# A change to a kernel

A Trainium2 kernel in raw Bass. Each change is traced through the code before it is run; then its result is given, and at the end why.

## The inputs

From the reference program:

~~~python
D_MODEL = 1024
BATCH = 1
SEQ = 1024
DEPTH = 1
DEC_BATCH = 8
DEC_SEQ = 8
PAST_LEN = 2048
PAGE_SIZE = 128
GLA_HEADS = 4
GLA_DK = 128
GLA_DV = 256
GLA_RANK = 16
GLA_TAU = 16.0
GLA_CHUNK = 64
SWA_HEADS = 16
SWA_KV_HEADS = 2
SWA_GROUP = SWA_HEADS // SWA_KV_HEADS
SWA_HEAD_DIM = 64
WINDOW = 128
SWA_BLOCK = WINDOW
PEER_HEADS = 8
PEER_NKEYS = 128
PEER_N_EXPERTS = PEER_NKEYS * PEER_NKEYS
PEER_QDIM = 256
PEER_HALF = PEER_QDIM // 2
PEER_TOPK = 16
PEER_BLOCK = 256
EPS = 1e-6
GLA_QK = GLA_HEADS * GLA_DK
GLA_V = GLA_HEADS * GLA_DV
SWA_Q = SWA_HEADS * SWA_HEAD_DIM
SWA_KV = SWA_KV_HEADS * SWA_HEAD_DIM
IN_SIZES = (GLA_QK, GLA_QK, GLA_V, GLA_V, GLA_RANK, SWA_Q, SWA_KV, SWA_KV, D_MODEL, D_MODEL)
IN_WIDTH = sum(IN_SIZES)
kernel_name = "gla_swa_sink_peer_hybrid_step"
_drawn_inputs = setup_inputs
def setup_inputs(seed: int = 0) -> dict:
    key = jax.random.key(seed)
    ks = jax.random.split(key, 24)
    f32 = jnp.float32
    nrm = lambda k, shp, s: jax.random.normal(k, shp, f32) * s
    win_buf = min(WINDOW, PAST_LEN)
    return {
        "x_prompt": nrm(ks[0], (BATCH, SEQ, D_MODEL), 1.0),
        "x_sample": nrm(ks[1], (DEC_BATCH, DEC_SEQ, D_MODEL), 1.0),
        "cache_win_k": nrm(ks[2], (DEPTH, DEC_BATCH, win_buf, SWA_KV_HEADS, SWA_HEAD_DIM), 1.0),
        "cache_win_v": nrm(ks[3], (DEPTH, DEC_BATCH, win_buf, SWA_KV_HEADS, SWA_HEAD_DIM), 1.0),
        "state_gla": nrm(ks[4], (DEPTH, DEC_BATCH, GLA_HEADS, GLA_DK, GLA_DV), 1.0),
        "norm_mix": 1.0 + nrm(ks[5], (DEPTH, D_MODEL), 0.02),
        "w_in": nrm(ks[6], (DEPTH, D_MODEL, IN_WIDTH), D_MODEL ** -0.5),
        "gla_w_decay": nrm(ks[7], (DEPTH, GLA_RANK, GLA_QK), GLA_RANK ** -0.5),
        "gla_b_decay": nrm(ks[8], (DEPTH, GLA_QK), 0.1),
        "gla_norm": 1.0 + nrm(ks[9], (DEPTH, GLA_DV), 0.02),
        "swa_sinks": nrm(ks[10], (DEPTH, SWA_HEADS), 0.5),
        "w_branch_a": nrm(ks[11], (DEPTH, GLA_V, D_MODEL), GLA_V ** -0.5),
        "w_branch_b": nrm(ks[12], (DEPTH, SWA_Q, D_MODEL), SWA_Q ** -0.5),
        "w_out": nrm(ks[13], (DEPTH, D_MODEL, D_MODEL), D_MODEL ** -0.5),
        "norm_ffn": 1.0 + nrm(ks[14], (DEPTH, D_MODEL), 0.02),
        "peer_w_q": nrm(ks[15], (DEPTH, D_MODEL, PEER_HEADS * PEER_QDIM), D_MODEL ** -0.5),
        "peer_keys1": nrm(ks[16], (DEPTH, PEER_HEADS, PEER_NKEYS, PEER_HALF), PEER_HALF ** -0.5),
        "peer_keys2": nrm(ks[17], (DEPTH, PEER_HEADS, PEER_NKEYS, PEER_HALF), PEER_HALF ** -0.5),
        "peer_u": nrm(ks[18], (DEPTH, PEER_N_EXPERTS, D_MODEL), D_MODEL ** -0.5),
        "peer_v": nrm(ks[19], (DEPTH, PEER_N_EXPERTS, D_MODEL), PEER_HEADS ** -0.5),
        "norm_final": 1.0 + nrm(ks[20], (D_MODEL,), 0.02),
    }
def setup_inputs(seed=0):
    import zlib
    import numpy as np
    out = dict(_drawn_inputs(seed))
    spreads = {}
    factors = {'gla_norm': 3.549, 'swa_sinks': 8.0, 'norm_final': 8.688, 'norm_ffn': 3.212}
    for name, (base, spread) in spreads.items():
        noise = np.random.default_rng([zlib.crc32(name.encode()), seed]).standard_normal(out[name].shape)
        drawn = base * np.exp(spread * noise) if base else spread * noise
        out[name] = __import__('jax').numpy.asarray(drawn.astype(out[name].dtype))
    for name, factor in factors.items():
        out[name] = (out[name] * factor).astype(out[name].dtype)
    return out
~~~

## The kernel

This version passes the check below. Parts that the changes do not touch are left out, as marked.

~~~python
import math
from contextlib import ExitStack
import concourse.bass as bass
from concourse import mybir
F32 = mybir.dt.float32
F32R = mybir.dt.float32r
U32 = mybir.dt.uint32
ALU = mybir.AluOpType
ACT = mybir.ActivationFunctionType
AX_X = mybir.AxisListType.X
P = 128
D = 1024
KT = D // P
SEQ = 1024
SEQS = 8
STEPS = 8
NSAMP = SEQS * STEPS
TOK = SEQ + NSAMP
TILES = SEQ // P
BANK = 512
GLA_HEADS, DK, DV, RANK = 4, 128, 256, 16
# ... lines 22 to 25 left out
SWA_HEADS, KV_HEADS, HD, WINDOW = 16, 2, 64, 128
GROUP = SWA_HEADS // KV_HEADS
MASKED = -1e30
HEADS, NKEYS, HALF, TOPK = 8, 128, 128, 16
# ... lines 30 to 32 left out
def wait(eng, sem, value):
    if not isinstance(value, int) or value > 0:
        eng.wait_ge(sem, value)
class Chain:
    def __init__(self, eng, sem):
        self.eng, self.sem, self.n = eng, sem, 0
# ... lines 39 to 53 left out
WIDTH = 2 * P
SMALL = RANK + 2 * KV_HEADS * HD
KV = KV_HEADS * HD
# ... lines 57 to 63 stand in the diff
BLOCK = 3 * P
class Span:
    def __init__(self, first, count, before, base, stretch):
        self.first, self.count = first, count
        self.n = count * P
        self.blocks = self.n // BLOCK
        self.index = before.index + 1 if before else 0
        self.item0 = before.item0 + before.items if before else 0
        self.tiles0 = before.tiles0 + before.count if before else 0
        self.blocks0 = before.blocks0 + before.blocks if before else 0
        self.base, self.stretch = base, stretch
        self.chunk_item, x = [0], 12.0
        self.item_x, self.item_us = [], []
# ... lines 77 to 83 left out
        self.decay_x = x + 2.0
        for kind in KINDS:
# ... lines 86 to 93 left out
    def at(self, x):
        return self.base + self.stretch * x
    def end(self):
        return self.at(self.end_x + 4.0)
    def low_items(self):
        return range(self.count + self.blocks, self.count + 2 * self.blocks)
    def items_until(self, kind):
        return self.chunk_item[len(KINDS) - KINDS[::-1].index(kind) + 1]
    def last_item(self, c):
        return self.item0 + self.chunk_item[c + 1] - 1
def merged(*streams):
    waiting = []
    for n, stream in enumerate(streams):
        place = next(stream, None)
        if place is not None:
            waiting.append((place, n, stream))
    while waiting:
        first = min(waiting, key=lambda item: item[:2])
        waiting.remove(first)
        place = next(first[2], None)
        if place is not None:
            waiting.append((max(place, first[0]), first[1], first[2]))
GROUP_TILES = 3
FEED_TILES = ((0,), (1, 2), (3, 4, 5), (6, 7, 8))
# ... lines 118 to 121 left out
MIX_US = 80.0
SAMPLE_US = 150.0
# ... lines 124 to 132 stand in the diff
    U_RING, V_RING = 8, 8
    RING = 3
    BR_PIECES, WO_PIECES, WQ_PIECES = KT, D // WIDTH, HEADS
    PIECES = BR_PIECES + WO_PIECES + WQ_PIECES
    x_dram, u_dram, v_dram, y_dram = i_("x"), i_("u"), i_("v"), o_["y"]
    with ExitStack() as ctx:
        def sb(name, shape, dt=F32):
            return ctx.enter_context(nc.sbuf_tensor(name, shape, dt))
# ... lines 141 to 145 left out
        S = sb("S", [P, GLA_HEADS, DV])
        g_final = sb("e_g_final", [P, D])
        def shared(fill):
            room = Room()
# ... lines 150 to 166 stand in the diff
                r.w, r.wl = [], []
                for part in range(2):
                    with nc.sbuf_tensor(f"{tag}w{part}", [P, KT * SMALL], F32) as raw:
# ... lines 170 to 176 stand in the diff
        top_idx = sb("e_top_idx", [P, 2, TOPK], U32)
        top_idxf = sb("e_top_idxf", [P, 2, TOPK])
# ... lines 179 to 197 left out
        stat = sb("e_stat", [P, 8])
        xn0 = sb("e_xn0", [P, D])
        def first_fill(r, sb):
# ... lines 201 to 210 left out
            r.keys = sb("a_keys", [P, 2 * HEADS, NKEYS])
        A = shared(first_fill)
        xn = [xn0, sb("e_xn1", [P, D])]
        zw = sb("e_zw", [P, 2, QUAD, 32 * LANE + 31])
        hy = sb("e_hy", [P, D])
        yo = sb("e_yo", [P, D])
        v_ring = sb("e_v_rows", [P, V_RING, D])
        with nc.sbuf_tensor("m_low", [P, HOLD_AT], F32):
# ... lines 219 to 230 stand in the diff
            r.kk = sb("kk", [P, KV_HEADS, 2, P])
            r.vv = sb("vv", [P, 2, KV])
# ... lines 233 to 237 left out
            r.qt = sb("qt", [P, 2, P])
# ... lines 239 to 279 left out
            r.pT = sb("n_pT", [P, SEQS, P])
            r.pT_new = sb("n_pT_new", [STEPS, SEQS, P])
# ... lines 282 to 287 stand in the diff
            r.gates = sb("f_gates", [P, 2, 2, BLOCK])
            r.xn = sb("f_xn", [P, 2, D])
# ... lines 290 to 296 stand in the diff
        A.oaT, A.obT = M.oaT, M.obT
        X = pb("X", [P, D])
# ... lines 299 to 326 left out
        m_done = sem("j_m_done")
        staged = sem("j_staged")
        stored = [sem(f"j_stored{s}") for s in range(3)]
        z_done = sem("j_z_done")
# ... lines 331 to 340 stand in the diff
        gate_ready = sem("m_gate_ready")
        s_done = sem("m_s_done")
# ... lines 343 to 349 left out
        rel_ready = sem("m_rel_ready")
        ex_done = sem("m_ex_done")
        kq_ready = sem("m_kq_ready")
        sc_done = sem("m_sc_done")
        kpT_ready = sem("m_kpT_ready")
        scm_ready = sem("m_scm_ready")
        su_done = sem("m_su_done")
# ... lines 357 to 458 left out
            return q_at(g, HEADS, 0) + 14.0
        def feed_of(t):
# ... lines 461 to 467 stand in the diff
            if t == 0:
                feed_at[0] = (max(place, early.end()) + 2.0, 0.95)
        feed_at[1] = (max(place, feed_at[0][0] + feed_us(0) * feed_at[0][1]) + 4.0, 1.05)
        place = feed_at[1][0] + (feed_us(1) + 6.0) * feed_at[1][1]
        for g in range(2, FEEDS):
            stretch = (1.05, 1.25)[g - 2]
            spans.append(Span(GROUP_TILES * (g - 1), GROUP_TILES, spans[-1], place, stretch))
            place = spans[-1].end() + 8.0
            for t in MIX_PHASES[g - 1]:
                mix_at[t] = (place, stretch)
                place += MIX_US * stretch
            if g == FEEDS - 1:
                sample_at = (place + 16.0, stretch)
# ... lines 481 to 487 stand in the diff
        def mix(t, x):
            base, stretch = mix_at[t]
            return base + stretch * x
        def sample(x):
            base, stretch = sample_at
            return base + stretch * x
# ... lines 494 to 500 left out
        for g in range(1, FEEDS):
            first = (FEED_TILES[g][0] * HEADS - 2) * TOPK
# ... lines 503 to 505 left out
        def at(t, h=0, k=0.0):
            if t < LAST:
                return at_slot((t * HEADS + h) * TOPK + k)
            if t == LAST:
                return at_slot(LAST * P + (h * (TOPK // 2) + k) * 1.5)
            return at_slot(LAST * P + P * 0.75 + (h * TOPK + k) * 0.5)
# ... lines 512 to 526 left out
        def held(g, kind, i):
            return kind in TOKEN_KINDS and g.first + i < LAST
        def held_by(t, kind):
            span = spans[t // GROUP_TILES]
            return span.item0 + span.items_until(kind)
# ... lines 532 to 537 stand in the diff
            return early_ps if g.index == 0 else late_ps
        def chunk_view(buffer, c):
            width = SMALL if c == 0 else WIDTH
# ... lines 541 to 543 left out
        def x_at(g, i):
            return g.at(1.0 + 4.0 * i)
        def project_rows(sp, g, r):
            yield g.at(0.0)
            if g.index:
                after_feed(sp, g.index)
            sp.dma_start(r.g_mix[:, :], i_("g_mix").to_broadcast([P, D])).then_inc(j_consts, 16)
            sp.dma_start(r.w_decay[:, :], i_("w_decay")).then_inc(j_consts, 16)
            sp.dma_start(r.b_decay[:, :], i_("b_decay")).then_inc(j_consts, 16)
            for i in range(g.count):
                yield x_at(g, i - 2) + 4.5
                n = g.tiles0 + i
                wait(sp, j_turned, 2 * (n - 1))
                row = (g.first + i) * P
                sp.dma_start(r.x[:, i % 2, :], x_dram[row:row + P, :]).then_inc(x_in[i % 2], 16)
        def project_weights(sp, g, r):
            for c in range(CHUNKS):
                yield g.at(0.5) if c < 2 else g.at(g.item_x[g.chunk_item[c - 1] - 1] + 4.5)
                q = CHUNKS * g.index + c
                if c < 2 and g.index:
                    after_feed(sp, g.index)
                if c >= 2:
                    sp.wait_ge(m_done, g.last_item(c - 2) + 1)
                if c == 0:
                    sp.dma_start(r.w[q % 2][:, :], i_("w_small").rearrange("p k n -> p (k n)")).then_inc(w_in[q % 2], 16)
                else:
                    sp.dma_start(r.w[q % 2][:, 0:KT * WIDTH], i_("w_big")[c - 1]).then_inc(w_in[q % 2], 16)
        def project_out(sp, g, r):
            def put(n, dst, src):
                item = g.item0 + n
                sp.wait_ge(staged, item + 1)
                sp.dma_start(dst, src).then_inc(stored[item % 3], 16)
            def out_at(n):
                return g.at(g.item_x[n] + g.item_us[n] + 2.0)
            def stage(n, width):
                return r.stage[:, (g.item0 + n) % 3, 0:width]
            n = 0
            for i in range(g.count):
                yield out_at(n)
                row = (g.first + i) * P
                put(n, z_kv[row:row + P, :], stage(n, 2 * KV))
                n += 1
            for b in range(g.blocks):
                yield out_at(n)
                col = g.first * P + b * BLOCK
                put(n, z_kT[:, col:col + BLOCK], stage(n, BLOCK))
                n += 1
            n += g.blocks
            for c, kind in enumerate(KINDS):
                nth = c - KINDS.index(kind)
                if kind in TOKEN_KINDS:
                    col = TOKEN_KINDS[kind] + nth * WIDTH
                    for i in range(g.count):
                        yield out_at(n)
                        row = (g.first + i) * P
                        if not held(g, kind, i):
                            put(n, z_tok[row:row + P, col:col + WIDTH], stage(n, WIDTH))
                        n += 1
                else:
# ... lines 603 to 624 stand in the diff
                yield x_at(g, i) + 0.5
                act.wait_ge(x_in[i % 2], 16 * (x_loads(g, i) + 1))
                act.activation(r.junk[:, :], r.x[:, i % 2, :], ACT.Square, accum_out=r.stat[:, i, 0:1]).then_inc(j_sq, 1)
                yield x_at(g, i) + 1.5
                act.wait_ge(j_rt_in, n + 1)
                act.activation(r.stat[:, i, 2:3], r.stat[:, i, 1:2], ACT.Sqrt).then_inc(j_rt, 1)
        def x_loads(g, i):
            return i // 2 + sum((span.count + 1 - i % 2) // 2 for span in spans[:g.index])
# ... lines 633 to 658 left out
        def project_take(act, g, r):
            def take_at(n):
                return g.at(g.item_x[n] + g.item_us[n] + 0.5)
            def take(n, width, func, scale=1.0):
                item = g.item0 + n
                act.wait_ge(m_done, item + 1)
                wait(act, stored[item % 3], 16 * stores_before(item))
                act.activation(r.stage[:, item % 3, 0:width], ps_of(g)[item % 3][:, 0:width], func, scale=scale).then_inc(staged, 1)
# ... lines 667 to 675 left out
            for b in range(g.blocks):
                yield take_at(n)
                item = g.item0 + n
                act.wait_ge(m_done, item + 1)
                act.activation(r.low[:, b * BLOCK:(b + 1) * BLOCK], ps_of(g)[item % 3][0:RANK, 0:BLOCK], ACT.Copy).then_inc(staged, 1)
                n += 1
            for c, kind in enumerate(KINDS):
                func = {"gg": ACT.Silu, "ga": ACT.Sigmoid, "gb": ACT.Sigmoid}.get(kind, ACT.Copy)
                nth = c - KINDS.index(kind)
                for i in range(g.count if kind in TOKEN_KINDS else 2 * g.blocks):
                    yield take_at(n)
                    if held(g, kind, i):
                        item = g.item0 + n
# ... lines 689 to 703 stand in the diff
                act.wait_ge(abs_done, 3 * head + 2)
                act.activation(r.la, r.la, ACT.Ln, bias=1.0).then_inc(abs_done, 1)
        def project_norm_dve(dve, chain, g, r):
            for i in range(g.count):
# ... lines 708 to 710 left out
                dve.tensor_scalar(r.stat[:, i, 1:2], r.stat[:, i, 0:1], 1.0 / D, EPS, ALU.mult, ALU.add).then_inc(j_rt_in, 1)
# ... lines 712 to 714 left out
                if i == 0:
                    dve.wait_ge(j_consts, 48 * (g.index + 1))
                dve.scalar_tensor_tensor(out=r.x[:, i % 2, :], in0=r.x[:, i % 2, :], scalar=r.stat[:, i, 3:4],
                                         in1=r.g_mix[:, :], op0=ALU.mult, op1=ALU.mult).then_inc(j_xn, 1)
        def project_low_rows(dve, g, r):
            for i in range(g.count):
                n = g.tiles0 + i
                for c in range(2):
                    yield turn_at(g, i) + 1.5 + 0.8 * c
                    dve.wait_ge(xh_ready, 2 * n + c + 1)
                    cols = slice(i * P, (i + 1) * P)
# ... lines 726 to 735 left out
        def project_decay_dve(dve, chain, g, r):
            for j in range(GLA_HEADS):
                head = GLA_HEADS * g.index + j
                yield decay_at(g, j) + 1.5
                dve.wait_ge(j_consts, 48 * (g.index + 1))
                wait(dve, b_ready, head)
                for b in range(g.blocks):
                    dve.wait_ge(z_done, GLA_HEADS * g.blocks0 + g.blocks * j + b + 1)
                    dve.tensor_scalar(r.z[:, b * BLOCK:(b + 1) * BLOCK], z_ps[b][:, 0:BLOCK], r.b_decay[:, j:j + 1], None,
                                      ALU.add).then_inc(z_taken, 1)
                yield decay_at(g, j) + 6.0 * g.blocks * g.stretch
                dve.wait_ge(abs_done, 3 * (head + 1))
                chain.link(dve.scalar_tensor_tensor(out=r.z, in0=r.z, scalar=0.0, in1=r.la, op0=ALU.min, op1=ALU.subtract))
                yield decay_at(g, j) + 7.0 * g.blocks * g.stretch
                for i in range(g.count):
                    cols = slice(i * P, (i + 1) * P)
# ... lines 752 to 758 stand in the diff
                yield turn_at(g, i)
                pe.wait_ge(j_xn, n + 1)
# ... lines 761 to 766 left out
        def project_products(pe, g, r):
            def product(n, c, width, lhs, rhs, first, last_of_chunk):
                item, q = g.item0 + n, CHUNKS * g.index + c
                wait(pe, staged, item - 2)
                out = ps_of(g)[item % 3][:, 0:width]
                for k in range(KT):
# ... lines 773 to 777 left out
                    if k == KT - 1:
                        last.then_inc(m_done, 1)
# ... lines 780 to 813 left out
        def project_decay(pe, g, r):
            for j in range(GLA_HEADS):
                yield decay_at(g, j)
                pe.wait_ge(staged, g.item0 + g.count + 2 * g.blocks)
                pe.wait_ge(j_consts, 48 * (g.index + 1))
                pe.wait_ge(xl_ready, 2 * (g.tiles0 + g.count))
                for b in range(g.blocks):
                    done = GLA_HEADS * g.blocks0 + g.blocks * j + b
                    if j:
# ... lines 823 to 834 stand in the diff
            sp.dma_start(M.sq[:, :, :], z_feat[8:16, :, t * P:(t + 1) * P].rearrange("h p n -> p h n")).then_inc(swa_in, 16)
            for half in range(2):
# ... lines 837 to 843 left out
        def mix_phase(t):
            return [n for n, tiles in enumerate(MIX_PHASES) if t in tiles][0]
        def mix_first(t):
            return t == MIX_PHASES[mix_phase(t)][0]
        def mix_last(t):
            return t == MIX_PHASES[mix_phase(t)][-1]
        def mix_loads(sp, t):
            if mix_first(t):
# ... lines 852 to 861 stand in the diff
                sp.dma_start(M.sinks[:, :], i_("sinks").to_broadcast([P, SWA_HEADS])).then_inc(m_consts, 16)
# ... lines 863 to 870 stand in the diff
                load_values(sp, t + 1)
        def group_place(t):
            g = feed_of(t)
            i = t - FEED_TILES[g][0]
            return g, i, slice(i * P, (i + 1) * P)
        def mix_out(sp, t):
# ... lines 877 to 881 left out
            sp.dma_start(ob_cols[t].rearrange("p (k n) -> p k n", k=KT), M.obT[:, t % GROUP_TILES, :, :]).then_inc(ob_stored, 16)
        def mix_copies(sp):
            yield mix(MIX_PHASES[-1][0], 30.0)
            for dst, src in ((o_["pk"], z_kv[SEQ - WINDOW:SEQ, 0:KV]), (o_["pv"], z_kv[SEQ - WINDOW:SEQ, KV:2 * KV])):
                sp.dma_start(dst, src).then_inc(out_copied, 16)
            for dst, src, new in ((o_["sk"], i_("cache_k_rows"), 0), (o_["sv"], i_("cache_v_rows"), KV)):
                sp.dma_start(dst[:, 0:WINDOW - STEPS, :], src[:, STEPS:WINDOW, :]).then_inc(out_copied, 16)
                sp.dma_start(dst[:, WINDOW - STEPS:WINDOW, :],
                             z_kv[SEQ:TOK, new:new + KV].rearrange("(b s) c -> b s c", s=STEPS)).then_inc(out_copied, 16)
            yield mix(TILES - 1, 68.0)
            sp.wait_ge(S_ready, GLA_HEADS * TILES)
            sp.dma_start(o_["ps"].rearrange("h d e -> d h e"), S[:, :, :]).then_inc(out_copied, 16)
        def score_pair(i, j):
            return (X, O)[i % 2][:, j * BANK:j * BANK + 2 * P]
        def update(h):
            return U[:, (h % 2) * DV:(h % 2 + 1) * DV]
# ... lines 898 to 904 stand in the diff
            if h == 0 and t:
                oa_left(act, t)
            for j in range(SUBS):
                ref = M.b[:, s, h, j * SUB + SUB // 2:j * SUB + SUB // 2 + 1]
                act.activation(M.rel[:, h % 2, j, :], M.b[:, s, h, :], ACT.Exp, bias=ref, scale=-1.0)
            act.activation(M.qt[:, h % 2, :], M.qt[:, h % 2, :], ACT.Exp)
            act.activation(M.eb[:, h % 2, :], M.b[:, s, h, :], ACT.Exp)
            act.activation(M.kp[:, h % 2, :], M.b[:, s, h, :], ACT.Exp, bias=M.b[:, s, h, P - 1:P], scale=-1.0).then_inc(ex_done, 1)
        def norm_squares(act, r, t, n):
            for h in range(GLA_HEADS):
                if h == 0:
                    act.wait_ge(o_done, GLA_HEADS * (t + 1))
                act.activation(r.oa[0:n, h * DV:(h + 1) * DV], O[0:n, h * DV:(h + 1) * DV], ACT.Square,
                               accum_out=r.stat[0:n, 0, h:h + 1]).then_inc(m_sq, 1)
        def norm_root(act, r, t, n):
            act.wait_ge(m_rt_in, t + 1)
            act.activation(r.stat[0:n, 2, :], r.stat[0:n, 1, :], ACT.Sqrt).then_inc(m_rt, 1)
        def mix_act(act, t):
# ... lines 923 to 931 left out
            for h in range(GLA_HEADS):
                yield mix(t, (34.5, 42.3, 53.5, 60.0)[h])
                act.wait_ge(sc_done, GLA_HEADS * t + h + 1)
                wait(act, su_done, GLA_HEADS * t + h - 1)
# ... lines 936 to 962 left out
        def mix_turn_act(act, t):
            g, i, cols = group_place(t)
# ... lines 965 to 969 left out
        def mix_turn(pe, t):
            g, i, cols = group_place(t)
# ... lines 972 to 978 left out
        def oa_left(eng, t):
            g, i, cols = group_place(t - 1)
            if kept(g):
                eng.wait_ge(oa_turned, 2 * t)
# ... lines 983 to 999 stand in the diff
            wait(dve, o_done, i - 1)
            chain.step(dve.scalar_tensor_tensor(out=M.qt[:, h % 2, :], in0=M.qt[:, h % 2, :], scalar=EXP_CLAMP,
                                                in1=M.q[:, s, h, :], op0=ALU.min, op1=ALU.mult))
            chain.step(dve.tensor_tensor(M.qb[:, h % 2, :], M.q[:, s, h, :], M.eb[:, h % 2, :], ALU.mult))
            dve.tensor_tensor(M.kp[:, h % 2, :], M.k[:, s, h, :], M.kp[:, h % 2, :], ALU.mult).then_inc(kq_ready, 1)
        def masked(dve, t, h):
            i = GLA_HEADS * t + h
            dve.wait_ge(sc_done, i + 1)
            dve.tensor_tensor(M.scm[:, h % 2, :], X[:, h * P:(h + 1) * P], M.causal[:, :], ALU.mult).then_inc(scm_ready, 1)
        def advance(dve, t, h):
            i = GLA_HEADS * t + h
            dve.wait_ge(su_done, i + 1)
            dve.scalar_tensor_tensor(out=S[:, h, :], in0=S[:, h, :], scalar=M.eb[:, h % 2, P - 1:P],
                                     in1=update(h), op0=ALU.mult, op1=ALU.add).then_inc(S_ready, 1)
        def gate_of(r, t):
            return r.gate if t == TILES else hold[:, 1, t % GROUP_TILES, :]
        def gate_norm(dve, r, t, n):
            gate = gate_of(r, t)
            if t < TILES:
                dve.wait_ge(staged, held_by(t, "gg"))
            else:
                dve.wait_ge(vgate_in, 16)
            dve.tensor_tensor(gate[0:n, :].rearrange("p (h e) -> p h e", h=GLA_HEADS),
                              gate[0:n, :].rearrange("p (h e) -> p h e", h=GLA_HEADS),
                              r.gn[0:n, :].unsqueeze(1).to_broadcast([n, GLA_HEADS, DV]), ALU.mult).then_inc(gate_ready, 1)
        def norm_mean(dve, r, t, n):
            dve.wait_ge(m_sq, GLA_HEADS * (t + 1))
            dve.tensor_scalar(r.stat[0:n, 1, :], r.stat[0:n, 0, :], 1.0 / DV, EPS, ALU.mult, ALU.add).then_inc(m_rt_in, 1)
        def norm_out(dve, chain, r, t, n):
# ... lines 1029 to 1031 left out
            for h in range(GLA_HEADS):
                cols = slice(h * DV, (h + 1) * DV)
# ... lines 1034 to 1116 left out
        def gla_update(pe, t, h):
# ... lines 1118 to 1123 left out
            pe.matmul(update(h), M.kpT[:, h % 2, :], hold[:, 0, t % GROUP_TILES, h * DV:(h + 1) * DV], start=True, stop=True).then_inc(su_done, 1)
        def mix_pe(pe, t):
            for i in range(SWA_HEADS // 2):
# ... lines 1127 to 1136 left out
                for j in range(2):
                    half = j * HD
                    last = pe.matmul(score_pair(i, j), M.sq[half:half + HD, i, :],
                                     M.kk[half:half + HD, 2 * i // GROUP, :, :].rearrange("d a n -> d (a n)"),
                                     start=True, stop=True)
                last.then_inc(s_done, 1)
# ... lines 1143 to 1149 stand in the diff
                yield mix(t, (32.0, 41.0, 53.4, 59.6)[h])
                gla_out(pe, t, h)
# ... lines 1152 to 1186 left out
        def sample_loads(sp):
            r, cols = N_, slice(SEQ, TOK)
            yield sample(-4.0)
# ... lines 1190 to 1195 stand in the diff
            sp.dma_start(r.causal[:, :], i_("samp_causal")).then_inc(n_gla_ins, 16)
            sp.dma_start(r.seg_rows[:, :], i_("seg_rows")).then_inc(n_gla_ins, 16)
            sp.dma_start(r.v[0:NSAMP, :], z_tok[cols, 0:D]).then_inc(n_gla_ins, 16)
            for h in range(2):
                sp.dma_start(r.st[:, h, :, :], i_("state")[:, h, :, :].rearrange("b d e -> d b e")).then_inc(n_st_in, 16)
                sp.wait_ge(n_st_in, 16 * (h + 1))
            yield sample(6.0)
            for half in range(2):
                sp.dma_start(r.sq[:, half:SWA_HEADS:2, :],
                             z_feat[8:16, half * HD:(half + 1) * HD, cols].rearrange("c d n -> d c n")).then_inc(n_ins, 16)
            for g in range(KV_HEADS):
                sp.dma_start(r.kk[:, :, g, 0:WINDOW], i_("cache_kT")[:, :, g, :]).then_inc(n_ins, 16)
                sp.dma_start(r.kk[:, :, g, WINDOW:KEYS],
                             z_kT[g * HD:(g + 1) * HD, cols].rearrange("d (b s) -> d b s", s=STEPS)).then_inc(n_ins, 16)
            sp.dma_start(r.vv[:, :, :], i_("cache_v")).then_inc(n_ins, 16)
            sp.dma_start(r.v_new[:, :, :], z_kv[cols, KV:2 * KV].rearrange("(b s) c -> s b c", s=STEPS)).then_inc(n_ins, 16)
            sp.dma_start(r.mask[:, :], i_("samp_mask")).then_inc(n_ins, 16)
            sp.dma_start(r.sink[:, :], i_("sink_rows")).then_inc(n_ins, 16)
            sp.dma_start(r.gn[:, :], i_("gla_norm").to_broadcast([P, DV])).then_inc(n_ins, 16)
            sp.dma_start(r.gate[0:NSAMP, :], z_tok[cols, D:2 * D]).then_inc(vgate_in, 16)
        def sample_states(sp):
            r = N_
            for h in range(GLA_HEADS):
                yield sample(22.0 * h + 21.5)
                sp.wait_ge(S_ready, HEADS0 + SEQS * (h + 1))
                sp.dma_start(o_["ss"][:, h, :, :].rearrange("b d e -> d b e"), r.st[:, h % 2, :, :]).then_inc(n_st_out, 16)
                if h + 2 < GLA_HEADS:
                    yield sample(22.0 * h + 26.0)
                    sp.wait_ge(n_st_out, 16 * (h + 1))
                    sp.dma_start(r.st[:, h % 2, :, :], i_("state")[:, h + 2, :, :].rearrange("b d e -> d b e")).then_inc(n_st_in, 16)
            yield sample(98.0)
            sp.wait_ge(oa_ready, TILES + 1)
            for half in range(2):
                sp.dma_start(oa_rows[LAST, half * NSAMP:(half + 1) * NSAMP, :], r.oa[0:NSAMP, :]).then_inc(oa_stored, 16)
            yield sample(142.0)
            sp.wait_ge(obT_ready, 2 * TILES + 1)
            for half in range(2):
                sp.dma_start(ob_cols[LAST].rearrange("p (k n) -> p k n", k=KT)[:, :, half * NSAMP:(half + 1) * NSAMP],
                             r.obT[:, :, :]).then_inc(ob_stored, 16)
# ... lines 1235 to 1266 left out
        def sample_dve(dve, chain):
            r, N = N_, NSAMP
            def exponents(h):
                s = h % 2
                blocks = r.b[:, h, :].rearrange("p (s i) -> p s i", s=SEQS)
# ... lines 1272 to 1443 left out
        def first_keys(sp):
            yield keys_at(0)
            sp.dma_start(A.keys[:, :, :], i_("keys")).then_inc(f_consts, 16)
        def feed_gates(sp, g):
            for j in range(KT):
# ... lines 1449 to 1455 left out
                cols = slice(first_tile(g) * P, tiles_by(g) * P)
# ... lines 1457 to 1534 left out
        def feed_residual(dve, g):
            for c in range(WO_PIECES):
                for i in range(size(g)):
                    yield feed(g, wo_at(g, c, i) + 4.0)
                    item = WO_PIECES * first_tile(g) + size(g) * c + i
# ... lines 1540 to 1542 left out
                    cols = slice(c * WIDTH, (c + 1) * WIDTH)
# ... lines 1544 to 1557 left out
        def feed_turn(pe, g):
            for what in range(1 if kept(g) else 0, 2):
                for i in range(size(g)):
                    n, row = turns_before(g) + own_turns(g) * what + i, first_tile(g) + i
                    yield feed(g, norm_at(g, i) + 7.0 if what else oa_at(g, i))
                    if what:
                        pe.wait_ge(f_xn_ready, row + 1)
                        src = room(g).xn[:, row % 2, :]
                    else:
                        pe.wait_ge(oa_in[i % 2], 16 * (i // 2 + 1))
                        src = room(g).xn[:, i % 2, :]
# ... lines 1569 to 1576 left out
        def feed_branches(pe, g):
            slot = first_tile(g) % GROUP_TILES
            for j in range(KT):
                q, n = PIECES * g + j, KT * g + j
                for b in range(2):
# ... lines 1582 to 1596 left out
                    src = room(g).obT if b else room(g).oaT
# ... lines 1598 to 1602 left out
        def feed_out(pe, g):
            for c in range(WO_PIECES):
                for i in range(size(g)):
                    yield feed(g, wo_at(g, c, i))
                    item, q = WO_PIECES * first_tile(g) + size(g) * c + i, PIECES * g + BR_PIECES + c
# ... lines 1608 to 1651 left out
        def score_loads(sp):
            for q in range(HEADS * (LAST + 1) // 2):
# ... lines 1654 to 1659 left out
                sp.dma_start(sc[:, q % 2, :, :].rearrange("p h n -> p (h n)"),
                             scores[t, :, h * 2 * NKEYS:(h + 2) * 2 * NKEYS]).then_inc(sc_in[q % 2], 16)
# ... lines 1662 to 1680 left out
                sp.dma_start(y_dram[t * P:t * P + n, :], yo[0:n, :]).then_inc(y_stored, 16)
        @block.sync
# ... lines 1683 to 1691 stand in the diff
            merged(*streams, score_loads(sp), expert_rows(sp), expert_out(sp))
            sp.wait_ge(out_copied, 16 * 7)
            sp.wait_ge(n_st_out, 16 * GLA_HEADS)
            sp.wait_ge(y_stored, 16 * (LAST + 1))
        @block.gpsimd
        def _(pool):
# ... lines 1698 to 1708 left out
            def u_gather(t, h, k):
                count = P * t + h * slots(t) + k
                wait(pool, u_used, count - U_RING + 1)
                index = expert_pair[:, h, k:k + 1] if t == LAST else expert[:, t % 2, h, k:k + 1]
                pool.indirect_dma_start(u_ring[:, count % U_RING, :], None, u_dram,
                                        bass.IndirectOffsetOnAxis(ap=index, axis=0)).then_inc(u_got[count % U_RING], 16)
# ... lines 1715 to 1781 left out
        def _(act):
            act.wait_ge(made, 5)
            streams = []
# ... lines 1785 to 1934 left out
        def finish_dve(dve, chain):
            for t in range(LAST + 1):
# ... lines 1937 to 1940 left out
                for c in range(2):
                    cols = slice(c * BANK, (c + 1) * BANK)
# ... lines 1943 to 1957 left out
        def _(dve):
            chain, side = Chain(dve, vstep), Chain(dve, sstep)
            dve.wait_ge(made, 5)
            streams = []
# ... lines 1962 to 1984 left out
        def expert_sums(pe):
            for t in range(LAST + 1):
                lanes = tokens(t) // 32
                for c in range(32):
# ... lines 1989 to 1994 left out
                    first, hot_col = P * t + lanes * c, 32 * at_c + 31 - c
                    for half in range(2):
                        cols = slice(half * BANK, (half + 1) * BANK)
# ... lines 1998 to 2005 left out
        def _(pe):
            pe.wait_ge(made, 5)
            streams = []
# ... lines 2009 to 2018 left out
        def sem(name):
            if name not in named:
                named[name] = ctx.enter_context(nc.semaphore(name))
            return named[name]
        stages(nc, sem, i, o)
def stages(nc, sem, i, o):
    scratch = lambda name, shape: nc.dram_tensor(name, shape, F32, kind="Internal").ap()
    z_tok = scratch("z_tok", (ROWS, 2 * D))
    z_feat = scratch("z_feat", (32, P, ROWS))
    z_kv = scratch("z_kv", (ROWS, 2 * KV))
    z_kT = scratch("z_kT", (KV, ROWS))
    z_b = scratch("z_b", (GLA_HEADS, P, ROWS))
# ... lines 2031 to 2038 left out
def kernel(**inputs):
# ... lines 2040 to 2046 left out
    gq, gk, gv, gg, glr, sq, sk, ga, gb = 0, 512, 1024, 2048, 3072, 3088, 4112, 4368, 5392
# ... lines 2048 to 2055 left out
    first = np.concatenate([np.full((P, P), MASKED), window[:, P:]], 1)
    step = np.arange(P)[:, None] % STEPS
    late = np.arange(WINDOW + STEPS)[None, :]
# ... lines 2059 to 2097 left out
~~~

## The check

Each version is built for the chip and then run in the instruction-level simulator with its race detector on. The run must end, and the outputs must be finite and agree with the reference within bounds. A version can fail by a data race, a semaphore race, a deadlock, NaN or inf, wrong values, a read of memory that it has not written, or a refusal by the build. The simulator fills memory that was never written with NaN and refuses most reads of bytes that still belong to an earlier tile. The race detector takes semaphore waits and drains, with what follows from them, as order. Queue order serves between TensorE's matmuls and transposes, except in the row-tile case below; on another engine it does not order a compute instruction's write after an earlier compute instruction's read, whatever the distance. It also counts as data races, when nothing orders them, two engines on one PSUM bank and 32-partition quadrant, reads included; two matmuls from different row tiles of one tiling mode into one bank and quadrant; and two Pool instructions in which different Q7 cores both read or both write the same 16 partitions, the cores being counted from each operand's start partition. A wait on an engine's compute instruction covers its earlier compute instructions. Most reads of SBUF or PSUM bytes last written under another tensor's name are refused, padding included.

## Change 1, to the kernel above

~~~diff
--- before.py
+++ after.py
@@ -57,7 +57,7 @@
 LAST = TILES
 ROWS = (TILES + 1) * P
 SPLITS = 4
-KINDS = (["gq"] * 2 + ["gk"] * 2 + ["v"] * 4 + ["sq"] * 4 + ["gg"] * 4 + ["ga"] * 4 + ["gb"] * 4)
+KINDS = (["v"] * 4 + ["sq"] * 4 + ["gq"] * 2 + ["gk"] * 2 + ["gg"] * 4 + ["ga"] * 4 + ["gb"] * 4)
 TOKEN_KINDS = {"v": 0, "gg": D}
 FEATURE_KINDS = {"gq": 0, "gk": 4, "sq": 8, "ga": 16, "gb": 24}
 CHUNKS = 1 + len(KINDS)
@@ -124,9 +124,9 @@
 KEYS = WINDOW + STEPS
 PER_BANK = BANK // KEYS
 QUAD = P // 32
-LANE = 8
-PAD = 64
-HOLD_AT = 18200
+LANE = 4
+FRONT = 1168
+HOLD_AT = 19224
 FIRST_ROWS = (HEADS - 2) * TOPK
 def layer_stage(nc, sem, i_, o_, z_tok, z_feat, z_kv, z_kT, z_b, oa_rows, ob_cols, h_rows, xn_rows, scores):
     QSCALE = DK ** -0.5
@@ -150,17 +150,19 @@
             with ExitStack() as held:
                 fill(room, lambda name, shape, dt=F32: held.enter_context(nc.sbuf_tensor(name, shape, dt)))
             return room
-        def project_room(tag, n):
+        def project_room(tag, n, under_keys):
             def fill(r, sb):
+                r.stage = sb(tag + "stage", [P, 3, BLOCK])
+                r.b_decay = sb(tag + "b_decay", [P, GLA_HEADS])
+                r.stat = sb(tag + "stat", [P, n // P, 4])
+                r.g_mix = sb(tag + "g_mix", [P, D])
+                r.junk = sb(tag + "junk", [P, D], mybir.dt.bfloat16)
+                late = sb(tag + "late", [P, max(3 * n, 2 * D)])
+                r.w_decay = sb(tag + "w_decay", [RANK, GLA_HEADS * DK])
+                if under_keys:
+                    sb(tag + "spare", [P, DK * GLA_HEADS])
                 r.xh = sb(tag + "xh", [P, KT, n], F32R)
                 r.xl = sb(tag + "xl", [P, KT, n], F32R)
-                r.stage = sb(tag + "stage", [P, 3, BLOCK])
-                r.g_mix = sb(tag + "g_mix", [P, D])
-                r.junk = sb(tag + "junk", [P, D], mybir.dt.bfloat16)
-                r.w_decay = sb(tag + "w_decay", [RANK, GLA_HEADS * DK])
-                r.b_decay = sb(tag + "b_decay", [P, GLA_HEADS])
-                r.stat = sb(tag + "stat", [P, n // P, 4])
-                late = sb(tag + "late", [P, max(3 * n, 2 * D)])
                 r.x = late[:, 0:2 * D].rearrange("p (s n) -> p s n", s=2)
                 r.z, r.la, r.low = late[:, 0:n], late[:, n:2 * n], late[0:RANK, 2 * n:3 * n]
                 r.wh = sb(tag + "wh", [P, KT * SMALL], F32R)
@@ -170,7 +172,7 @@
                         r.w.append(raw)
                     r.wl.append(sb(f"{tag}wl{part}", [P, KT * SMALL], F32R))
             return shared(fill)
-        rooms = [project_room("ja_", BLOCK)]
+        rooms = [project_room("ja_", BLOCK, False)]
         u_ring = sb("e_u_rows", [P, U_RING, D])
         sc = sb("e_sc", [P, 2, 2, 2 * NKEYS])
         top_val = sb("e_top_val", [P, 2, TOPK])
@@ -219,12 +221,12 @@
             with nc.sbuf_tensor("m_hold", [P, 2, GROUP_TILES, D], F32) as raw:
                 hold = raw
         def mix_fill(r, sb):
-            sb("m_pad", [P, PAD])
+            sb("m_front", [P, FRONT])
             r.oaT = hold[:, 0, :, :].rearrange("p i (k n) -> p i k n", k=KT)
             r.obT = hold[:, 1, :, :].rearrange("p i (k n) -> p i k n", k=KT)
-            r.q = sb("q", [P, 2, GLA_HEADS, P])
-            r.k = sb("k", [P, 2, GLA_HEADS, P])
-            r.b = sb("b", [P, 2, GLA_HEADS, P])
+            r.b = sb("b", [P, GROUP_TILES, GLA_HEADS, P])
+            r.q = sb("q", [P, GROUP_TILES, GLA_HEADS, P])
+            r.k = sb("k", [P, GROUP_TILES, GLA_HEADS, P])
             r.stat = sb("p_stat", [P, 4, GLA_HEADS])
             r.gn = sb("gn", [P, DV])
             r.sq = sb("sq", [P, KT, P])
@@ -282,6 +284,7 @@
         def feed_fill(r, sb):
             r.oaT = r.xnT = M.oaT
             r.obT = M.obT
+            r.s_sb = sb("f_s_sb", [P, 2, GROUP_TILES, 2 * NKEYS])
             r.ring = sb("f_ring", [P, RING, KT * WIDTH])
             r.mT = sb("f_mT", [P, KT, BLOCK])
             r.hs = hold[:, 1, :, :]
@@ -290,7 +293,6 @@
             r.g_ffn = sb("f_g_ffn", [P, D])
             r.keys = sb("f_keys", [P, 2 * HEADS, NKEYS])
             r.q_sb = sb("f_q_sb", [P, 2, BLOCK])
-            r.s_sb = sb("f_s_sb", [P, 2, GROUP_TILES, 2 * NKEYS])
             r.stat = sb("f_stat", [P, GROUP_TILES, 4])
         M, N_ = shared(mix_fill), shared(sample_fill)
         F = shared(feed_fill)
@@ -331,10 +333,9 @@
         z_taken = sem("j_z_taken")
         abs_done = sem("j_abs")
         b_ready = sem("j_b")
-        b_stored = sem("j_b_stored")
+        qkb_stored = sem("j_qkb_stored")
         m_consts = sem("m_consts")
         zeroed = sem("m_zeroed")
-        gla_in = [sem(f"m_gla_in{s}") for s in range(2)]
         swa_in = sem("m_swa_in")
         vv_in = sem("m_vv_in")
         vgate_in = sem("m_vgate_in")
@@ -461,7 +462,7 @@
             return [g for g in range(FEEDS) if t in FEED_TILES[g]][0]
         mix_at, feed_at, spans = {}, {}, [Span(0, GROUP_TILES, None, 0.0, 1.0)]
         early = spans[0]
-        place = max(early.decay_x + 52.0, early.item_x[early.items_until("sq") - 1] + 14.0)
+        place = max(early.decay_x + 52.0, early.item_x[early.items_until("gk") - 1] + 14.0)
         for t, stretch in zip(MIX_PHASES[0], (1.3, 1.2, 1.05)):
             mix_at[t] = (place, stretch)
             place += MIX_US * stretch
@@ -481,7 +482,7 @@
                 place += 16.0 + SAMPLE_US * stretch
             feed_at[g] = (place + (4.0 if kept(g) else 10.0), stretch)
             place = feed_at[g][0] + (feed_us(g) + 6.0) * stretch
-        rooms += 2 * [project_room("jb_", BLOCK)]
+        rooms += 2 * [project_room("jb_", BLOCK, True)]
         def feed(g, x):
             base, stretch = feed_at[g]
             return base + stretch * x
@@ -532,6 +533,8 @@
         low_items = [span.item0 + n for span in spans for n in span.low_items()]
         low_items += [span.item0 + span.chunk_item[c] + i for span in spans for c, kind in enumerate(KINDS, 1)
                       for i in range(span.count) if held(span, kind, i)]
+        low_items += [span.item0 + span.chunk_item[c] + i for span in spans for c, kind in enumerate(KINDS, 1)
+                      for i in range(2 * span.blocks) if kind in ("gq", "gk")]
         def stores_before(item):
             return sum(1 for n in range(item % 3, item, 3) if n not in low_items)
         def ps_of(g):
@@ -603,22 +606,27 @@
                     for half in range(2):
                         for b in range(g.blocks):
                             yield out_at(n)
+                            if kind in ("gq", "gk"):
+                                n += 1
+                                continue
                             col = g.first * P + b * BLOCK
                             put(n, z_feat[FEATURE_KINDS[kind] + 2 * nth + half, :, col:col + BLOCK], stage(n, BLOCK))
                             n += 1
         def decay_at(g, j):
             return g.at(g.decay_x + 10.0 * g.blocks * j)
-        def project_decay_out(sp, g, r):
-            for j in range(GLA_HEADS):
-                yield decay_at(g, j) + 9.0 * g.blocks * g.stretch
-                sp.wait_ge(b_ready, GLA_HEADS * g.index + j + 1)
-                sp.dma_start(z_b[j, :, g.first * P:g.first * P + g.n], r.la).then_inc(b_stored, 16)
+        def sample_keys_out(sp):
+            g = spans[-1]
+            last = g.items_until("gk") - 1
+            yield g.at(g.item_x[last] + g.item_us[last] + 2.0)
+            sp.wait_ge(staged, g.item0 + last + 1)
+            sp.wait_ge(b_ready, GLA_HEADS * len(spans))
+            for dst, src in ((z_b[:, :, SEQ:TOK], M.b), (z_feat[4:8, :, SEQ:TOK], M.k), (z_feat[0:4, :, SEQ:TOK], M.q)):
+                sp.dma_start(dst.rearrange("h p n -> p h n"), src[:, LAST % GROUP_TILES, :, 0:NSAMP]).then_inc(qkb_stored, 16)
         def after_items(sp, g, n):
             for s in range(3):
                 sp.wait_ge(stored[s], 16 * stores_before(g.item0 + n + (s - g.item0 - n) % 3))
         def after_project(sp, g):
             after_items(sp, g, g.items)
-            sp.wait_ge(b_stored, 16 * GLA_HEADS * (g.index + 1))
         def project_norm_act(act, g, r):
             for i in range(g.count):
                 n = g.tiles0 + i
@@ -689,15 +697,23 @@
                         act.wait_ge(m_done, item + 1)
                         act.activation(hold[:, TOKEN_KINDS[kind] // D, i, nth * WIDTH:(nth + 1) * WIDTH],
                                        ps_of(g)[item % 3][:, 0:WIDTH], func).then_inc(staged, 1)
+                    elif kind in ("gq", "gk"):
+                        item, head = g.item0 + n, 2 * nth + i
+                        act.wait_ge(m_done, item + 1)
+                        if g.index:
+                            act.wait_ge(b_ready, GLA_HEADS * (g.index + 1))
+                        act.activation((M.q if kind == "gq" else M.k)[:, :, head, :],
+                                       ps_of(g)[item % 3][:, 0:BLOCK].rearrange("p (i n) -> p i n", i=GROUP_TILES), func,
+                                       scale=QSCALE if kind == "gq" else 1.0).then_inc(staged, 1)
                     else:
-                        take(n, WIDTH if kind in TOKEN_KINDS else BLOCK, func, QSCALE if kind == "gq" else 1.0)
+                        take(n, WIDTH if kind in TOKEN_KINDS else BLOCK, func)
                     n += 1
         def project_decay_act(act, g, r):
             for j in range(GLA_HEADS):
                 head = GLA_HEADS * g.index + j
                 yield decay_at(g, j) + 3.0 * g.blocks * g.stretch
                 act.wait_ge(z_taken, g.blocks * (j + 1) + GLA_HEADS * g.blocks0)
-                wait(act, b_stored, 16 * head)
+                wait(act, b_ready, head)
                 act.activation(r.la, r.z, ACT.Abs).then_inc(abs_done, 1)
                 act.wait_ge(abs_done, 3 * head + 1)
                 act.activation(r.la, r.la, ACT.Exp, scale=-1.0).then_inc(abs_done, 1)
@@ -752,7 +768,8 @@
                     kept = keep[:, 1 if g.first + i == LAST else 0, :]
                     chain.step(dve.tensor_tensor_scan(r.la[:, cols], kept, r.z[:, cols], 0.0, ALU.mult, ALU.add))
                 chain.settle()
-                dve.tensor_scalar(r.la, r.la, 1.0 / 16.0, None, ALU.mult).then_inc(b_ready, 1)
+                dve.tensor_scalar(M.b[:, :, j, :], r.la.rearrange("p (i n) -> p i n", i=GROUP_TILES), 1.0 / 16.0, None,
+                                  ALU.mult).then_inc(b_ready, 1)
         def project_turn(pe, g, r):
             for i in range(g.count):
                 n = g.tiles0 + i
@@ -823,12 +840,6 @@
                         pe.wait_ge(z_taken, done - g.blocks + 1)
                     pe.matmul(z_ps[b][:, 0:BLOCK], r.w_decay[:, j * DK:(j + 1) * DK], r.low[:, b * BLOCK:(b + 1) * BLOCK],
                               start=True, stop=True).then_inc(z_done, 1)
-        def load_gla(sp, t):
-            s = t % 2
-            wait(sp, su_done, GLA_HEADS * (t - 1))
-            cols = slice(t * P, (t + 1) * P)
-            for dst, src in ((M.b, z_b[:, :, cols]), (M.k, z_feat[4:8, :, cols]), (M.q, z_feat[0:4, :, cols])):
-                sp.dma_start(dst[:, s, :, :], src.rearrange("h p n -> p h n")).then_inc(gla_in[s], 16)
         def load_swa(sp, t):
             old, start_col, width = (1, 0, P) if t == 0 else (0, t * P - P, 2 * P)
             wait(sp, s_done, 8 * t)
@@ -852,10 +863,8 @@
                 yield mix(t, -4.0)
                 if t == 0:
                     after_items(sp, early, early.items_until("sq"))
-                    sp.wait_ge(b_stored, 16 * GLA_HEADS)
                 else:
                     after_project(sp, spans[mix_phase(t)])
-                load_gla(sp, t)
                 load_swa(sp, t)
                 sp.dma_start(M.mask[:, :, :], i_("mask")).then_inc(m_consts, 16)
                 sp.dma_start(M.causal[:, :], i_("causal")).then_inc(m_consts, 16)
@@ -863,8 +872,6 @@
                 sp.dma_start(M.gn[:, :], i_("gla_norm").to_broadcast([P, DV])).then_inc(m_consts, 16)
                 load_values(sp, t)
             if not mix_last(t):
-                yield mix(t, 10.0)
-                load_gla(sp, t + 1)
                 yield mix(t, 24.0)
                 load_swa(sp, t + 1)
                 yield mix(t, 82.0)
@@ -898,7 +905,7 @@
         def exp_at(h):
             return (4.0, 7.0, 39.5, 47.8)[h]
         def gla_exp(act, t, h):
-            i, s = GLA_HEADS * t + h, t % 2
+            i, s = GLA_HEADS * t + h, t % GROUP_TILES
             act.wait_ge(rel_ready, i + 1)
             wait(act, o_done, i - 1)
             wait(act, sc_done, i - 1)
@@ -983,17 +990,19 @@
             else:
                 eng.wait_ge(oa_stored, 16 * (i + 1))
         def exponents(dve, chain, t, h):
-            i, s = GLA_HEADS * t + h, t % 2
+            i, s = GLA_HEADS * t + h, t % GROUP_TILES
             if h == 0:
-                dve.wait_ge(gla_in[s], 48 * (t // 2 + 1))
+                dve.wait_ge(b_ready, GLA_HEADS * (t // GROUP_TILES + 1))
             wait(dve, sc_done, i - 1)
             blocks = M.b[:, s, h, :].rearrange("p (j i) -> p j i", j=SUBS)
             view = M.qt[:, h % 2, :].rearrange("p (j i) -> p j i", j=SUBS)
             dve.tensor_tensor(view, blocks, blocks[:, :, SUB // 2:SUB // 2 + 1].to_broadcast([P, SUBS, SUB]),
                               ALU.subtract).then_inc(rel_ready, 1)
         def rescale(dve, chain, t, h):
-            i, s = GLA_HEADS * t + h, t % 2
+            i, s = GLA_HEADS * t + h, t % GROUP_TILES
             dve.wait_ge(ex_done, i + 1)
+            if h == 0:
+                dve.wait_ge(staged, held_by(t, "gk"))
             chain.step(dve.scalar_tensor_tensor(out=M.rel[:, h % 2, :, :], in0=M.rel[:, h % 2, :, :], scalar=EXP_CLAMP,
                                                 in1=M.k[:, s, h, :].unsqueeze(1).to_broadcast([P, SUBS, P]),
                                                 op0=ALU.min, op1=ALU.mult))
@@ -1143,7 +1152,6 @@
             for h in range(GLA_HEADS):
                 yield mix(t, (28.0, 36.8, 45.0, 56.6)[h])
                 if h == 0:
-                    pe.wait_ge(gla_in[t % 2], 48 * (t // 2 + 1))
                     pe.wait_ge(staged, held_by(t, "v"))
                     pe.wait_ge(s_taken, 8 * (t + 1))
                 gla_scores(pe, t, h)
@@ -1190,6 +1198,7 @@
             sp.wait_ge(oa_stored, 16 * (TILES - FEED_TILES[KEPT][0]))
             sp.wait_ge(ob_stored, 16 * (TILES - FEED_TILES[KEPT][0]))
             sp.wait_ge(S_ready, HEADS0)
+            sp.wait_ge(qkb_stored, 48)
             for dst, src in ((r.b, z_b[:, :, cols]), (r.k, z_feat[4:8, :, cols]), (r.q, z_feat[0:4, :, cols])):
                 sp.dma_start(dst[:, :, :], src.rearrange("h p n -> p h n")).then_inc(n_gla_ins, 16)
             sp.dma_start(r.seg_cols[:, :, :], i_("seg_cols")).then_inc(n_gla_ins, 16)
@@ -1683,9 +1692,9 @@
         def _(sp):
             streams = []
             for g, r in zip(spans, rooms):
-                streams += [project_rows(sp, g, r), project_weights(sp, g, r), project_out(sp, g, r), project_decay_out(sp, g, r)]
+                streams += [project_rows(sp, g, r), project_weights(sp, g, r), project_out(sp, g, r)]
             streams += [mix_loads(sp, t) for t in range(TILES)] + [mix_out(sp, t) for t in range(TILES) if not kept(feed_of(t))]
-            streams += [mix_copies(sp), first_keys(sp), sample_loads(sp), sample_states(sp)]
+            streams += [sample_keys_out(sp), mix_copies(sp), first_keys(sp), sample_loads(sp), sample_states(sp)]
             for g in range(FEEDS):
                 streams += [feed_loads(sp, g), feed_gates(sp, g), feed_rows(sp, g), feed_pieces(sp, g),
                             feed_rows_out(sp, g), feed_scores_out(sp, g)]
~~~

### Trace

1. Hunks in order.
- `KINDS` puts v and sq ahead of gq and gk.
- `LANE` 8→4, `PAD` 64→`FRONT` 1168, `HOLD_AT` 18200→19224.
- `project_room` is reordered, with a 512-word `spare` for `jb_`.
- `mix_fill`: `b`, `q`, `k` get three slots each.
- `f_s_sb` moves to the front of F.
- `qkb_stored` replaces `b_stored`; `gla_in` goes.
- The early place uses "gk"; `low_items` gains the gq/gk items.
- `project_out` skips gq/gk; `sample_keys_out` is new.
- ACT writes `M.q`/`M.k` from PSUM, and DVE writes `M.b`.
- `load_gla` and its waits go; `exponents` waits `b_ready`, `rescale` waits `staged`.
- `sample_loads` waits `qkb_stored` 48.

2. Space, in words per partition. `zw` was 2·4·287 = 2296 and is now 2·4·159 = 1272, so 1024 are freed. `HOLD_AT` grows by 1024, so the top of `m_hold` stays put. The `jb_` room, by tensor sizes alone: 1152+4+12 = 1168, then 1024 (`g_mix`) + 512 (`junk`, bf16) = 2704, `late` 2048 → 4752, `w_decay` → 5264, `spare` → 5776, `xh` and `xl` → 11920, `wh` 2176 and two w parts (each `wl` reuses its raw bytes) → about 18448. That is under 19224. F sums to 1536+6144+3072+1536+2048+1024+2048+768+12 = 18188, also under. M grows by 1104+1536 = 2640; its full sum stands partly on left-out lines.

3. Does room A reach into the new `b`? After `xn0`, the old distance to `M.q` was 1024+2296+1024+1024+8192+64 = 13624. The new distance to `M.b` is 12536+1168 = 13704. The live tensors start no lower than before, so the lower base is compensated.

4. Overlay of M on `jb_`: `M.b` spans 1168..2704, about `g_mix` and `junk`. `M.q` and `M.k` span 2704..5776, about `late`, `w_decay` and `spare`. Does DVE's `M.b` write meet a live `g_mix` or `junk`? It follows `z_done`, whose PE instruction waited `xl_ready`. That follows the transposes, which wait `j_xn`, after the last `g_mix` read; `junk`'s Square precedes through `j_sq` and the root chain. Closed.

5. Do ACT's `M.q`/`M.k` writes destroy `la`, `low` or `w_decay` in use? For spans 1 and 2 the take has `act.wait_ge(b_ready, GLA_HEADS * (g.index + 1))`: 8, then 12. The last `b_ready` follows the last `la` read and all four `z_done`, hence the PE reads of `low` and `w_decay`. Span 0 uses `ja_`, elsewhere, and needs no such wait.

6. Can that wait deadlock ACT on its own queue? With one block per span, decay head 3 starts at `decay_x`+30 and ends near +39. Before gq now stand 12 v items and 8 sq items, each eight k-steps with high and low products. If each k-step takes three products at bf16 rate, that is about 2.6 and 3.8 us, some 60 in all. The decay instructions would come out ahead on ACT. The exact item times are left out, so this rests on that margin.

7. `la` reuse: the next Abs has `wait(act, b_ready, head)`. For head 1 it waits 1, posted by the instruction that reads `la` into `M.b`. This replaces the store wait correctly, since no DMA reads `la` now.

8. Stage counts: gq/gk items touch no `r.stage`. They enter `low_items` as 2·blocks per chunk, matching the skip in `project_out`, which still advances `n`. `staged` still rises once per item, so PE's `wait(pe, staged, item - 2)` holds.

9. Reads in the mix. t=0 waits `b_ready` 4, t=3 waits 8, t=7 waits 12; slots are t%3. ACT's reads of `M.b` follow `rel_ready`, posted by DVE after that wait. `rescale` at h=0 waits `staged` through gk; later heads follow it on DVE. PE loses `gla_in`, but the rescaled operands appear to arrive through `kq_ready`; the body of `gla_scores` is left out.

10. The next span overwriting `M.b`: its `g_mix` DMA stands behind `after_feed`, and the feed consumes the mix outputs. The old `f_s_sb` at 16640..18176 overlapped the old second w part (about 15760..17936), whose load also stands behind `after_feed`. The score store therefore already had to be covered there.

11. `load_gla` also gave DVE, through `gla_in`, an order behind `after_project`. Does `exponents` for t=3 now write `M.qt` over `xh`, `xl` or weights while PE runs gb? `b_ready` 8 does not cover gb, and `sc_done` 11 is older. ACT is covered by its own takes, which wait `m_done`. For DVE an earlier wait of the same tile must do it. A window score's `s_done` comes from a PE instruction issued after every product, and matmuls complete in order as the Trainium skill's TensorE page states. PE needs `s_taken` 32 by place 28, so scores probably start near place 0, while `exponents` need only precede 4.0. The order in the DVE mix stream is left out; the printed lines neither show that wait nor rule it out.

12. Sample path: slot `LAST % 3` = 2, 64 columns of four heads. Three stores give 48, and the loads wait 48 before reading DRAM and reusing the bytes. The Trainium skill's DMA page asks for that full completion count. The sources wait `b_ready` 12 and `staged` past the last gk.

13. Host order: `w_big[c - 1]` is indexed by chunk. The packing is left out; it must follow `KINDS`, and nothing printed contradicts that. The uses of `LANE` are mostly left out too; 32·4+31 columns suit a `LANE` of 4.

14. Forecast. The overlays match but for a few words and each printed producer has a wait. The riskiest new access is DVE's first `M.qt` write at t=3, which depends on an earlier score wait. If that wait is absent, a data race is the first failure. The `b_ready` wait in the ACT take closes the `M.q`/`M.k` overlay. A pass is somewhat more likely.

Verdict before the run: it passes the check (chance of passing: 60 in 100).

### Result

The version failed with a data race.

~~~text
RaceCondition: Single-core race (core 0)
WRITE(qt) without proper synchronization with prior op READ(jb_xl) which is PE instruction #4200, but this WRITE is only synchronized with PE instructions through #4162.
Prior Instruction I-25571 :  PE Matmult out=[dt.float32@X_set+512:[[1024, 128], [1, 384]]] in=[dt.float32r@jb_xl_set+1536:[[3072, 128], [1, 384]], dt.float32r@jb_wh_set+1152:[[2176, 128], [1, 128]]] start_tensor_calc=False stop_tensor_calc=False tile_size=(128, 128) tile_position=(0, 0) 
Current Instruction I-15093 : DVE TensorTensor wait:S[m_sc_done]>=11 out=[dt.float32@qt_set:[[256, 128], [1, 128]]] in=[dt.float32@b_set:[[1536, 128], [1, 128]], dt.float32@b_set+8:[[1536, 128], [16, 8], [0, 16]]] op=AluOpType.subtract  update:S[m_rel_ready]++1
~~~

## Trying a fix

Step 11 found this. The DVE write of `qt`, waiting `m_sc_done` 11, is t=3, h=0; PE #4200 still reads `jb_xl`, and DVE is ordered only through #4162. `b_ready` 8 stops short of the products. The repair must count span 1's last `m_done`, and span 2's at t=6.

~~~diff
--- before.py
+++ after.py
@@ -993,4 +993,7 @@
             i, s = GLA_HEADS * t + h, t % GROUP_TILES
             if h == 0:
+                if t and mix_first(t):
+                    span = spans[mix_phase(t)]
+                    dve.wait_ge(m_done, span.item0 + span.items)
                 dve.wait_ge(b_ready, GLA_HEADS * (t // GROUP_TILES + 1))
             wait(dve, sc_done, i - 1)
~~~

The last `m_done` of a span follows all its PE reads, so `qt` is free, and ACT inherits the order through `rel_ready`. The old `gla_in` wait stood behind `after_project`, a stronger condition, so a deadlock is unlikely. Tile 0 is exempt, since span 0 lies in `ja_` and runs on beside the mix. No space total or count changes. The remaining risk is a second lost order in left-out lines, or in the reordered rooms, that this race hid. Chance of passing: 72 in 100.

The patched version passed the check.

The run confirms that a wait for the span's last product removes the race, and that no second fault stood behind it in this check; the patched version was not run on a chip. It cures the fault: `M.qt` is written only after the reads of the bytes beneath it. The direct writes of `M.b`, `M.q` and `M.k` stay. The overlap of `exponents` at the first tile of a later phase with that span's last products is given up, and that overlap was the fault.

## Why change 1 failed

The deciding rule is the check's: semaphore waits or drains, with what follows from them, must order a write after the earlier read of the same bytes by another engine. Before the change, `gla_in[s]` gave it. `load_gla` stood on SP behind `after_project`, whose store counts implied the span's last product. On a chip the Trainium skill's overview page calls unsynchronised concurrent access a real hazard: an early write would feed exponent differences into the products.

The trace in hindsight. Step 11 asked the right question and did not close it. It named what was needed, an earlier wait of the same tile, and then leaned on window scores that "probably start near place 0". No printed line in `exponents` makes DVE wait for them. The DVE mix stream is left out, so step 11 was right that the printed lines do not rule such a wait out. The message settles it: the write is ordered with PE only through #4162, so no wait before it on DVE covered #4200. Even without the run, the printed wait that tied this write to the finished span was deleted, and its replacement counts the decay alone, as step 11 noted for gb. The race should have been the forecast.

Step 14 rightly named this write as the riskiest. It went wrong in calling a pass more likely on the ground that "each printed producer has a wait": a producer's wait does not by itself cover other readers of overlaid bytes. The rule behind step 5, that a write over the room must wait for the last reads of the bytes it covers, applied to `M.qt` as well; there the last reads are the span's products. Step 5's own overlay held, and the patched version keeps it.

To carry over. When a change removes or narrows a wait, as here where direct on-chip writes replace a DMA load, list every older access that the wait also ordered. Then check that the waits that remain still order each write over those bytes, overlaid buffers included.
